# A change to a kernel

A Trainium2 kernel in raw Bass. Each change is traced through the code before it is run; then its result is given, and at the end why.

## The inputs

From the reference program:

~~~python
D_MODEL = 1024
BATCH = 1
SEQ = 1024
DEPTH = 2
DEC_BATCH = 8
DEC_SEQ = 8
PAST_LEN = 8192
PAGE_SIZE = 128
GLA_HEADS = 4
GLA_DK = 32
GLA_DV = 64
GLA_WIDTH = GLA_HEADS * GLA_DV
GLA_LOWRANK = 16
GLA_GATE_TAU = 16.0
GLA_CHUNK = 32
LRU_WIDTH = 256
LRU_BLOCKS = 4
LRU_BLOCK_W = LRU_WIDTH // LRU_BLOCKS
CONV_WIDTH = 4
LRU_C = 8.0
MLA_HEADS = 8
MLA_NOPE = 64
MLA_ROPE = 32
MLA_V = 64
MLA_WIDTH = MLA_HEADS * MLA_V
MLA_Q_LORA = 256
MLA_KV_LORA = 128
ROPE_THETA = 10000.0
ATTN_Q_BLOCK = 128
MIX_WIDTH = GLA_WIDTH + LRU_WIDTH + MLA_WIDTH
D_FF = -(-8 * D_MODEL // (3 * 256)) * 256
DEEPNORM_ALPHA = (2.0 * DEPTH) ** 0.25
DEEPNORM_BETA = (8.0 * DEPTH) ** -0.25
IN_SIZES = (GLA_HEADS * GLA_DK, GLA_HEADS * GLA_DK, GLA_WIDTH, GLA_WIDTH, GLA_LOWRANK,
            LRU_WIDTH, LRU_WIDTH, MLA_Q_LORA, MLA_KV_LORA, MLA_ROPE)
IN_COLS = sum(IN_SIZES)
kernel_name = 'hybrid_gla_rglru_mla_deepnorm_adaln_step'
~~~

The reference program's inputs, by name, type and shape:

~~~text
x_prompt: float32 [1, 1024, 1024]
x_sample: float32 [8, 8, 1024]
c_prompt: float32 [1, 1024]
c_sample: float32 [8, 1024]
state_gla: float32 [2, 8, 4, 32, 64]
state_lru: float32 [2, 8, 256]
state_conv: float32 [2, 8, 3, 256]
cache_ckv: float32 [2, 640, 128, 128]
cache_krope: float32 [2, 640, 128, 32]
page_table: int32 [8, 64]
ln_in_g: float32 [1024]
ln_in_b: float32 [1024]
w_ada: float32 [2, 1024, 6144]
b_ada: float32 [2, 6144]
w_in: float32 [2, 1024, 1712]
gla_w_gate: float32 [2, 16, 128]
gla_b_gate: float32 [2, 128]
gla_norm_g: float32 [2, 64]
lru_conv_w: float32 [2, 4, 256]
lru_conv_b: float32 [2, 256]
lru_w_a: float32 [2, 4, 64, 64]
lru_b_a: float32 [2, 256]
lru_w_x: float32 [2, 4, 64, 64]
lru_b_x: float32 [2, 256]
lru_lambda: float32 [2, 256]
mla_q_norm_g: float32 [2, 256]
mla_w_uq: float32 [2, 256, 8, 96]
mla_kv_norm_g: float32 [2, 128]
mla_w_uk: float32 [2, 128, 8, 64]
mla_w_uv: float32 [2, 128, 8, 64]
w_out: float32 [2, 1024, 1024]
ln1_g: float32 [2, 1024]
ln1_b: float32 [2, 1024]
ffn_w_gu: float32 [2, 1024, 5632]
ffn_w_down: float32 [2, 2816, 1024]
ln2_g: float32 [2, 1024]
ln2_b: float32 [2, 1024]
~~~

## The kernel

This version passes the check below. Parts that the changes do not touch are left out, as marked.

~~~python
from contextlib import ExitStack
import numpy as np
import concourse.bass as bass
from concourse import mybir
F32 = mybir.dt.float32
BF16 = mybir.dt.bfloat16
F32R = mybir.dt.float32r
I32 = mybir.dt.int32
ALU = mybir.AluOpType
ACT = mybir.ActivationFunctionType
AX = mybir.AxisListType
P = 128
D = 1024
KD = D // P
DEPTH = 2
# ... lines 16 to 19 left out
T = TP + TS
NBLK = 9
# ... lines 22 to 35 left out
ALPHA = (2.0 * DEPTH) ** 0.25
# ... lines 37 to 45 left out
Q_ADA, Q_LN1G, Q_LN1B, Q_LN2G, Q_LN2B = 0, 48, 56, 64, 72
Q_CW, Q_CB, Q_BA, Q_BX, Q_LAM, Q_N = 80, 88, 90, 92, 94, 96
M_SH1, M_SC1, M_G1, M_SH2, M_SC2, M_G2 = 0, 8, 16, 24, 32, 40
C_ID, C_GP, C_LP, C_MP, C_GS, C_LS, C_MS, C_BD = 0, 128, 388, 516, 644, 780, 844, 908
C_CM, C_ONE, C_SM, C_RT, C_RC, C_CS, C_RM, C_SEL, C_II, C_N = 1164, 1292, 1420, 1932, 2220, 3308, 3820, 3828, 3837, 3901
# ... lines 51 to 92 left out
def build(nc, a, out, n_phys):
    ctx = ExitStack()
    with ctx:
        base0 = -(-nc.sbuf_base // 64) * 64
        def at(name, off, shape, dt=F32):
            return nc.alloc_sbuf_tensor_at(name, shape, dt, offset=base0 + off)[:]
        o_xt, o_ht, o_c = 0, KD * T * 4, 2 * KD * T * 4
# ... lines 100 to 102 left out
        CST = at("consts", o_c, [P, C_N])
# ... lines 104 to 108 left out
        ADA = at("adaT", o, [P, 48, 9]); o += up(48 * 36)
        PRM = at("params", o, [P, Q_N]); o += up(Q_N * 4)
# ... lines 111 to 138 left out
        def bank(i, n=1):
            return PSUM[:, i:i + n, :].rearrange("p b x -> p (b x)")
# ... lines 141 to 144 left out
        def sem(name):
            s = held[-1].enter_context(nc.semaphore(name))
            taken.append(s.num)
            return s
# ... lines 149 to 172 left out
        def bc(ap, n):
            return ap.unsqueeze(len(ap.shape)).to_broadcast(list(ap.shape) + [n])
# ... lines 175 to 186 left out
        def row_norm(name, y_row, g_row, b_row, added, yc):
# ... lines 188 to 210 left out
            def finish(dve, lk, blk):
# ... lines 212 to 218 left out
                dve.scalar_tensor_tensor(y_row(blk)[0:n], y_row(blk)[0:n], RS[0:n, blk % 2, :], halves(b_row[0:n]),
                                         ALU.mult, ALU.add).then_inc(yc, 1)
# ... lines 221 to 223 left out
        def group_norm(name, zr, g_col, b_col, sh, sc, added, rows_at, back_psum):
# ... lines 225 to 289 left out
            def keep(eng, par, g, c):
# ... lines 291 to 294 left out
                affine(eng, XT[:, c, t0:t0 + w], back_psum(g, c)[:, 0:w], PRM[:, g_col + c:g_col + c + 1],
                       PRM[:, b_col + c:b_col + c + 1]).then_inc(xt[par], 1)
            def modulate(eng, par, g, t0, t1, one=None):
                eng.wait_ge(tb, KD * (g + 1))
                eng.wait_ge(xt[par], 4 * g + 4)
                for k in range(par, KD, 2) if one is None else (par + 2 * one,):
                    affine(eng, HT[:, k, t0:t1], XT[:, k, t0:t1], ADA[:, sc + k, 0:1],
                           ADA[:, sh + k, 0:1]).then_inc(md[par], 1)
            def params(dve):
                dve.tensor_scalar(PRM[:, g_col:g_col + 16], PRM[:, g_col:g_col + 16], ALPHA, None, ALU.mult).then_inc(xd, 1)
                dve.wait_ge(xd, 1)
            def samples(dve):
# ... lines 307 to 310 left out
                dve.tensor_tensor(hs, xs, bc(ADA[:, sc:sc + KD, 1:9], ST), ALU.mult).then_inc(pm, 1)
                dve.wait_ge(pm, 1)
                dve.tensor_tensor(hs, hs, bc(ADA[:, sh:sh + KD, 1:9], ST), ALU.add).then_inc(md[1], 1)
# ... lines 314 to 329 left out
        def modulate_samples(eng, done, sh, sc):
            for c in range(KD):
                hs = HT[:, c, TP:T].rearrange("p (b t) -> p b t", b=SB)
                xs = XT[:, c, TP:T].rearrange("p (b t) -> p b t", b=SB)
                eng.tensor_tensor(hs, xs, bc(ADA[:, sc + c, 1:9], ST), ALU.mult).then_inc(done, 1)
            eng.wait_ge(done, KD)
            for c in range(KD):
                hs = HT[:, c, TP:T].rearrange("p (b t) -> p b t", b=SB)
                eng.tensor_tensor(hs, hs, bc(ADA[:, sh + c, 1:9], ST), ALU.add).then_inc(done, 1)
# ... lines 339 to 355 left out
        def ada_vectors(eng, done, ps, m_0, m_1):
            eng.tensor_tensor(ADA[:, m_0:m_1], ps[:, m_0 * 9:m_1 * 9].rearrange("p (m n) -> p m n", n=9),
                              bc(PRM[:, Q_ADA + m_0:Q_ADA + m_1], 9), ALU.add).then_inc(done, 1)
# ... lines 359 to 364 left out
        def of(name, at=None):
            v = a[name] if name in a else out[name]
            names = "abcdefg"[:len(v.shape) - 1]
            return v[bass.ds(layer[0] if at is None else at, 1)].rearrange(f"o {' '.join(names)} -> (o {names[0]}) {' '.join(names[1:])}")
        layer = [None]
# ... lines 370 to 374 left out
        def ada_quarter(pe, acc, src, k):
            j = k % 4
            return pe.matmul(acc[32 * j:32 * j + 9], CTT[:, k, :], src, start=(k < 4), stop=(k >= 4))
# ... lines 378 to 380 left out
        AEV = at("ada_rows", (end - 1024) // 32 * 32, [P, 256])
        ADA_PAIRS, ADA_BLK = 24, 3
        def ada_row(m):
            return None if m < M_G1 else DEPTH - 1 - layer[0]
        def ada_load(eng, pairs, s_aw, s_aa, done=0):
            for q, p in list(enumerate(pairs))[done:]:
                if q >= NWA:
                    eng.wait_ge(s_aa, q - NWA + 1)
                eng.dma_start(WAN[q % NWA], of("w_ada", ada_row(2 * p))[2 * p:2 * p + 2].rearrange(
                    "m p k n -> p m k n")).then_inc(s_aw[q % NWA], 16)
        def ada_turn(pe, p):
            for m in (2 * p, 2 * p + 1):
                ins = pe.matmul(bank(7)[:, m * 9:m * 9 + 9], AEV[:, (m % 2) * P:(m % 2) * P + P],
                                CST[:, C_SEL:C_SEL + 9], start=True, stop=True)
            return ins
        def ada_pair(pe, pairs, q, s_aw, s_ac, s_aa):
            if q:
                pe.wait_ge(s_ac, q)
                ada_turn(pe, pairs[q - 1])
            pe.wait_ge(s_aw[q % NWA], 16 * (q // NWA + 1))
            for k in range(KD):
                ins = ada_quarter(pe, bank(6)[:, 0:256].rearrange("p (m n) -> p m n", m=2), WAN[q % NWA][:, :, k, :], k)
            ins.then_inc(s_aa, 1)
        def ada_keep(act, q, s_aa, s_ac):
            act.wait_ge(s_aa, q + 1)
            act.copy(AEV, bank(6)[:, 0:256]).then_inc(s_ac, 1)
# ... lines 407 to 418 left out
        assert o_b <= o_tokb - KD * CB * 4 and o_b1 + (KD - KB0) * CB * 4 <= end and o_b1 + KD * P * 4 <= end
        o_raw = (o_b1, o_in, o_in + KD * P * 4)
        o_thi = (o_small, o_in + 2 * KD * P * 4, o_in + 3 * KD * P * 4)
        WTR = [at(f"w_in_T_{i}", o, [P, KD, P]) for i, o in enumerate(o_raw)]
        WTL = [at(f"w_in_T_lo_{i}", o, [P, KD, P]) for i, o in enumerate(o_raw)]
        WTH = [at(f"w_in_T_hi_{i}", o, [P, KD, P]) for i, o in enumerate(o_thi)]
        KRN = at("kr_turned", o_small + KD * P * 4, [P, NBLK, ROPE])
        assert o_small + KD * P * 4 + NBLK * ROPE * 4 <= r1
        o = o_tokb - NBLK * CA * 4 - 2 * T * 4
        assert o >= o_bh
# ... lines 429 to 433 left out
        assert o <= o_tokb - NBLK * CA * 4
        o = o_xt
        XC = at("lru_xc", o, [P, 2, T]); o += up(2 * T * 4)
        o_lr = o
        LR = at("lru_r", o, [P, 2, T]); o += up(2 * T * 4)
        o_li = o
        LI = [at(f"lru_i_{c}", o + c * T * 4, [P, T]) for c in range(2)]
        LV = [at(f"lru_inv_{c}", o + c * T * 4, [P, T]) for c in range(2)]
# ... lines 442 to 448 stand in the diff
        CVO = at("conv_new", o, [P, 2, 9, 3]); o += up(2 * 27 * 4 + 8)
        H0 = at("lru_h0", o, [P, 2, SB]); o += up(2 * SB * 4)
        HN = at("lru_hn", o, [P, 2, 9]); o += up(72 + 24)
        SPL = at("softplus", o, [P, 2, 2]); o += up(32)
        SP8 = at("softplus8", o, [P, 2]); o += up(32)
# ... lines 454 to 459 stand in the diff
        def stage_in():
            s_mm = sem("in_group_done")
# ... lines 462 to 480 stand in the diff
                return at_item[("T", j, 2)] + 1
            s_wb = [sem(f"w_in_B_{k}_in") for k in range(KD)]
            s_wa, s_wt, s_p = sem("w_in_A_in"), [sem(f"w_in_T_{i}_in") for i in range(3)], sem("params_in")
            s_hh, s_hl, s_bh, s_bl, s_ah, s_al, s_th, s_tl = (sem(x) for x in (
                "in_h_rounded", "in_h_rest", "w_B_rounded", "w_B_rest", "w_A_rounded", "w_A_rest", "w_T_rounded", "w_T_rest"))
# ... lines 486 to 491 stand in the diff
            def wbh(k):
# ... lines 493 to 496 left out
            gx = GX.rearrange("p b x -> p (b x)")
            def was_read(eng, g):
                eng.wait_ge(s_ev[reader(g)], rank[g])
            with nc.Block() as block:
                @block.sync
                def _(sp):
                    for k in range(KD):
                        sp.dma_start(WBR[:, k], of("w_in_B")[:, k]).then_inc(s_wb[k], 16)
                    sp.dma_start(WAR, of("w_in_A")).then_inc(s_wa, 16)
                    sp.dma_start(PRM[:, 0:Q_ADA + M_G1], of("params")[:, 0:Q_ADA + M_G1]).then_inc(s_p, 16)
                    sp.dma_start(PRM[:, Q_ADA + M_G1:Q_ADA + 48],
                                 of("params", ada_row(M_G1))[:, Q_ADA + M_G1:Q_ADA + 48]).then_inc(s_p, 16)
                    sp.dma_start(PRM[:, Q_ADA + 48:Q_N], of("params")[:, Q_ADA + 48:Q_N]).then_inc(s_p, 16)
                    sp.dma_start(XKEPT, XT.rearrange("p k t -> p (k t)")).then_inc(s_xs, 16)
                    sp.wait_ge(s_xs, 16)
                    sp.dma_start(WG[0:LOWRANK], of("gla_w_gate")).then_inc(s_wg, 16)
                    sp.dma_start(WG[LOWRANK:LOWRANK + 1], of("gla_b_gate")).then_inc(s_wg, 16)
                    sp.dma_start(CVS, of("conv_state")).then_inc(s_li, 16)
                    sp.dma_start(WLRU, of("w_lru")).then_inc(s_li, 16)
                    sp.dma_start(H0, of("lru_state")).then_inc(s_li, 16)
# ... lines 517 to 522 stand in the diff
                            sp.wait_ge(s_mm, A_END)
                        else:
                            sp.wait_ge(s_mm, t_end(j - 3))
                        sp.dma_start(WTR[j % 3], of("w_in_T")[:, :, i * P:i * P + P]).then_inc(s_wt[j % 3], 16)
                        if j == 0:
                            sp.dma_start(GK, of("mla_kv_norm_g").partition_broadcast(P)).then_inc(s_mg, 16)
                            sp.dma_start(GQ, of("mla_q_norm_g").partition_broadcast(P)).then_inc(s_mg, 16)
                    sp.wait_ge(s_cv, 1)
                    sp.dma_start(of("conv_out"), CVO).then_inc(s_out, 16)
                    sp.wait_ge(s_hn, 1)
                    sp.dma_start(of("lru_out"), HN).then_inc(s_out, 16)
                    sp.wait_ge(s_out, 32)
                    sp.wait_ge(s_p, 48)
                @block.tensor
                def _(pe):
                    def part(g, k):
                        kind, i, n = items[g]
# ... lines 540 to 545 left out
                        wh, wl, w = (WAH[:, k, :], WAL[:, k, :], CA) if kind == "A" else (wbh(k), WBL[:, k, :], CB)
                        return three_passes(pe, bank(g % 8)[0:r, 0:w], HIN[:, k, t0:t0 + r], HIL[:, k, t0:t0 + r],
                                            wh, wl, first, last)
                    def glr_turned(g, x):
                        b0, b1 = GCHUNKS[x]
                        if x == 0:
                            was_read(pe, NBLK - 1)
                            was_read(pe, NBLK - 2)
                        for b in range(b0, b1):
                            n = rows(b)
                            ins = pe.transpose(bank(g % 8)[0:LOWRANK, (b - b0) * P:(b - b0) * P + n], TOKB[0:n, b, 0:LOWRANK],
                                               CST[0:n, C_ID:C_ID + n])
                        return ins
                    def glr_gate(g, x):
                        b0, b1 = GCHUNKS[x]
                        pe.wait_ge(s_wg, 32)
                        was_read(pe, at_item[("G", x, 0)])
                        for b in range(b0, b1):
                            n = rows(b)
# ... lines 565 to 570 stand in the diff
                        pe.wait_ge(s_xc, c + 1)
                        return pe.matmul(bank(g % 8)[:, 0:n], WLRU[:, w, c, :], XC[:, c, t0:t0 + n], start=True, stop=True)
                    for k in range(KD):
                        pe.wait_ge(s_hl, k + 1)
                        pe.wait_ge(s_bl, k + 1)
                        for g in range(8):
                            ins = part(g, k)
                            if k == KD - 1:
                                ins.then_inc(s_mm, 1)
                    for g in range(8, len(items)):
                        kind, i, n = items[g]
                        was_read(pe, g - 8)
                        if kind == "G":
                            ins = glr_turned(g, i)
                        elif kind == "W":
# ... lines 586 to 591 stand in the diff
                            for k in range(KD):
                                if kind == "A" and i == 0:
                                    pe.wait_ge(s_al, k + 1)
                                ins = part(g, k)
                        ins.then_inc(s_mm, 1)
                def read(eng, par, g):
                    def put(o, i, scale=None):
                        if scale is not None and par == 0:
                            return eng.mul(o, i, scale)
                        if scale is not None:
                            return eng.tensor_scalar(o, i, scale, None, ALU.mult)
                        return eng.copy(o, i) if par == 0 else eng.tensor_copy(o, i)
                    kind, i, n = items[g]
                    eng.wait_ge(s_mm, g + 1)
                    ps = bank(g % 8)
                    if kind == "A":
                        ins = put(TOKA[0:rows(i), i, :], ps[0:rows(i), 0:CA])
                    elif kind == "B":
                        ins = put(TOKB[0:rows(i), i, :], ps[0:rows(i), 0:CB])
                    else:
                        t0, w = GROUPS[n]
                        wp = min(t0 + w, TP) - t0
                        i = TSEQ[i]
                        if i == 0:
                            ins = put(GQT[:, t0:t0 + w], ps[:, 0:w], DK ** -0.5)
                        elif i == 1:
                            ins = put(GKT[:, t0:t0 + w], ps[:, 0:w])
                        else:
                            ins = put(LXP[:, i - 2, 3 + t0:3 + t0 + wp], ps[:, 0:wp])
                            if wp < w:
                                ins = put(LXS[:, i - 2, :, 3:3 + ST],
                                          ps[:, wp:w].rearrange("p (b t) -> p b t", b=SB))
                    ins.then_inc(s_ev[par], 1)
                @block.scalar
                def _(act):
# ... lines 627 to 630 left out
                    def latent_squares():
                        act.wait_ge(s_mz, 1)
                        was_read(act, NBLK - 1)
                        was_read(act, NBLK - 2)
# ... lines 635 to 642 left out
                    def glr_kept(g, x):
# ... lines 644 to 646 left out
                        act.wait_ge(s_mm, g + 1)
                        act.copy(GLT[0:LOWRANK, b0 * P:b0 * P + w], bank(g % 8)[0:LOWRANK, 0:w]).then_inc(s_ev[0], 1)
                    def log_gates():
                        act.wait_ge(s_p, 48)
                        lk(act.activation(SPL[:, 0, :], PRM[:, Q_LAM:Q_LAM + 2], ACT.Abs))
                        lk(act.activation(SPL[:, 0, :], SPL[:, 0, :], ACT.Exp, scale=-1.0))
                        for x, (b0, b1) in enumerate(GCHUNKS):
                            n, w = gate_rows(x)
                            g = at_item[("W", x, 0)]
                            act.wait_ge(s_mm, g + 1)
                            ins = act.activation(gx[0:n, b0 * P:b0 * P + w], bank(g % 8)[0:n, 0:w], ACT.Abs)
                        lk(ins)
                        for x, (b0, b1) in enumerate(GCHUNKS):
# ... lines 660 to 663 left out
                        for x, (b0, b1) in enumerate(GCHUNKS):
                            n, w = gate_rows(x)
                            v = gx[0:n, b0 * P:b0 * P + w]
                            act.activation(v, v, ACT.Ln, bias=1.0).then_inc(s_a, 1)
                        act.activation(SPL[:, 1, :], SPL[:, 0, :], ACT.Ln, bias=1.0).then_inc(s_sp, 1)
                    def silu():
                        act.wait_ge(s_z, 1)
                        was_read(act, A_END - 1)
                        was_read(act, A_END - 2)
                        act.activation(TOKA[:, :, 256:512], TOKA[:, :, 256:512], ACT.Silu).then_inc(s_sw, 1)
                    def sigmoid(g, c, k):
                        w, (t0, n) = k // 3, GROUPS[k % 3]
                        dst, b = ((LR[:, c], Q_BA), (LI[c], Q_BX))[w]
                        if c == 0 and k == 0:
                            was_read(act, at_item[("W", 2, 0)])
                        act.wait_ge(s_mm, g + 1)
                        act.activation(dst[:, t0:t0 + n], bank(g % 8)[:, 0:n], ACT.Sigmoid,
                                       bias=PRM[:, b + c:b + c + 1]).then_inc(s_ev[0], 1)
# ... lines 682 to 695 left out
                            act.activation(LV[c], LV[c], ACT.Exp, scale=-1.0).then_inc(s_lv, 1)
                    def root():
# ... lines 698 to 703 stand in the diff
                        act.wait_ge(s_mm, g + 1)
                        act.activation(LG[:, TSEQ[i] - 4, t0:t0 + w], bank(g % 8)[:, 0:w],
                                       ACT.Gelu_apprx_tanh).then_inc(s_ev[0], 1)
# ... lines 707 to 713 left out
                    for g, (kind, i, n) in enumerate(items):
                        if (kind, i) == ("A", 6):
# ... lines 716 to 718 left out
                        if reader(g) == 0:
                            if kind == "G":
# ... lines 721 to 726 stand in the diff
                                read(act, 0, g)
                        if (kind, i) == ("A", 2):
                            latent_squares()
                        if (kind, i) == ("A", 5):
# ... lines 731 to 738 left out
                def _(dve):
# ... lines 740 to 743 left out
                    def kr_rope():
                        v = CST[:, C_RT:C_RT + NBLK * 32].rearrange("p (b x) -> p b x", b=NBLK)
# ... lines 746 to 749 left out
                        was_read(dve, NBLK - 1)
                        was_read(dve, NBLK - 2)
# ... lines 752 to 756 left out
                        dve.tensor_tensor(k2, k2, KRS[:, 1], ALU.add)
# ... lines 758 to 768 left out
                    def gate_kept(g, x):
                        b0, b1 = GCHUNKS[x]
                        n, w = gate_rows(x)
                        gb = GB.rearrange("p b x -> p (b x)")
# ... lines 773 to 778 stand in the diff
                        lk(dve.tensor_tensor(SP8, SP8, SPL[:, 1, :], ALU.add))
                        lk(dve.tensor_scalar(SP8, SP8, LRU_C, None, ALU.mult))
                    def conv(c):
                        g = at_item[("T", c, 2)]
                        was_read(dve, g)
                        was_read(dve, g - 1)
                        dve.wait_ge(s_st, 1)
                        for sample in (False, True):
                            y, ys = XC[:, c, 0:TP], XC[:, c, TP:T].rearrange("p (b t) -> p b t", b=SB)
                            for kk in range(4):
                                w = PRM[:, Q_CW + 4 * c + kk:Q_CW + 4 * c + kk + 1]
                                x, xs = LXP[:, c, kk:kk + TP], LXS[:, c, :, kk:kk + ST]
                                o_, i_ = (ys, xs) if sample else (y, x)
                                if kk == 0:
                                    lk(dve.tensor_scalar(o_, i_, w, PRM[:, Q_CB + c:Q_CB + c + 1], ALU.mult, ALU.add))
                                else:
                                    ins = dve.scalar_tensor_tensor(o_, i_, w, o_, ALU.mult, ALU.add)
# ... lines 796 to 798 left out
                    def decay(c):
                        was_read(dve, at_item[("L", c, 2)])
# ... lines 801 to 805 left out
                    def scan(c):
# ... lines 807 to 813 left out
                        lk(dve.tensor_tensor(us, us, H0[:, c, :], ALU.add))
                        lk(dve.memset(as_, 0.0))
                        dve.tensor_tensor_scan(XC[:, c], an, u, 0.0, ALU.mult, ALU.add).then_inc(s_h, 1)
# ... lines 817 to 831 left out
                    for g, (kind, i, n) in enumerate(items):
                        if (kind, i) == ("A", 6):
                            split(0)
# ... lines 835 to 841 stand in the diff
                            latent_norms()
                        if (kind, i, n) == ("T", 0, 2):
                            softplus()
                            conv(0)
# ... lines 846 to 851 stand in the diff
                        if (kind, i, n) == ("T", 3, 2):
                            factors()
# ... lines 854 to 856 left out
                def _(pool):
# ... lines 858 to 863 left out
                    pool.wait_ge(s_mm, A_END)
# ... lines 865 to 875 left out
                    for j in range(2):
                        was_read(pool, at_item[("T", j, 2)])
                        was_read(pool, at_item[("T", j, 1)])
# ... lines 879 to 884 left out
                    for c in range(2):
                        was_read(pool, at_item[("L", c, 5)])
# ... lines 887 to 898 left out
        SSC = at("gla_sample_states", o, [P, SB, DV]); o += up(SB * DV * 4)
        Q2M = at("gla_q_by_seq", o, [P, SB, TS]); o += up(SB * TS * 4)
# ... lines 901 to 907 stand in the diff
            s_si, s_out, s_z, s_mx = sem("gla_states_in"), sem("gla_stored"), sem("gla_zeroed"), sem("lru_mixed")
            s_cum, s_cl, s_e, s_f, s_at_, s_am, s_o, s_u, s_uh, s_s, s_bd = (sem(x) for x in (
# ... lines 910 to 912 left out
                "gla_o_copied", "sample_factors", "gla_rms_sum", "gla_rms_root", "gla_gated", "gla_turned",
                "gla_turn_read_act", "gla_turn_read_dve"))
# ... lines 915 to 921 stand in the diff
            assert sum(PER_STEP) == len(pairs)
            def pairs_of(s):
# ... lines 924 to 928 left out
            with nc.Block() as block:
                @block.sync
                def _(sp):
                    ada_load(sp, pairs[:2], s_aw, s_aa)
                    sp.dma_start(SSC, of("gla_state")).then_inc(s_si, 16)
                    ada_load(sp, pairs, s_aw, s_aa, 2)
                    sp.wait_ge(s_s, SMP)
                    sp.dma_start(of("gla_prompt"), SR[:, 4 * SMP % 12]).then_inc(s_out, 16)
                    sp.wait_ge(s_s, NBLK)
                    sp.dma_start(of("gla_sample"), SSC).then_inc(s_out, 16)
# ... lines 939 to 950 left out
                def _(pe):
                    def cumulate(blk):
# ... lines 953 to 957 left out
                        pe.matmul(ps[:, 0:2 * n], GB[0:n, blk, :], CST[0:n, cg:cg + 2 * n], start=True, stop=True)
                        pe.matmul(ps[0:n, 2 * P:3 * P], CST[0:n, cl:cl + n], GB[0:n, blk, :], start=True, stop=True)
# ... lines 960 to 1035 left out
                    pe.wait_ge(s_ac, len(pairs))
                    ada_turn(pe, pairs[-1]).then_inc(s_at, 1)
# ... lines 1038 to 1115 left out
                def _(dve):
                    lk = chain(dve, "gla_dve")
                    dve.memset(bank(6)[:, 0:256], 0.0).then_inc(s_az, 1)
                    def first(blk):
# ... lines 1120 to 1130 left out
                        if blk == SMP:
# ... lines 1132 to 1134 left out
                            dve.tensor_tensor(K2M, K2[0:TS, blk % 2, :].unsqueeze(1).to_broadcast([TS, SB, P]),
                                              bc(CST[0:TS, C_RM:C_RM + SB], P), ALU.mult).then_inc(s_k2, 1)
# ... lines 1137 to 1153 left out
                    def states(blk):
                        dve.wait_ge(s_u, blk + 1)
                        x, ch = EX[:, blk % 2, 2], length(blk)
                        if blk == SMP:
# ... lines 1158 to 1160 left out
                            dve.tensor_tensor(SSC, SSC, bank(4).rearrange("p (b v) -> p b v", b=SB),
                                              ALU.add).then_inc(s_s, 1)
# ... lines 1163 to 1175 left out
                    def squares(i):
# ... lines 1177 to 1182 left out
                        dve.tensor_reduce(GS[:, H_GLA * b0:H_GLA * b1], x.rearrange("p b (h v) -> p (b h) v", h=H_GLA),
                                          AX.X, ALU.add).then_inc(s_n, 1)
# ... lines 1185 to 1222 left out
        HP = H // 2
# ... lines 1224 to 1243 left out
        def stage_mla_prompt():
# ... lines 1245 to 1260 left out
            QORD = (7, 0, 6, 1, 5, 2, 4, 3)
            def probs(i):
                return (PRS if i // 2 % 2 else PRL)[:, i % 2]
            items = [(hp, qb, f) for hp in range(HP) for qb in QORD for f in range(2)]
# ... lines 1265 to 1288 left out
            with nc.Block() as block:
                @block.sync
                def _(sp):
                    sp.dma_start(WUK0, of("mla_w_uk")[:, 0:4 * NOPE]).then_inc(s_inw, 16)
                    sp.dma_start(WUK1, of("mla_w_uk")[:, 4 * NOPE:8 * NOPE]).then_inc(s_inw, 16)
                    sp.dma_start(WUV, of("mla_w_uv")).then_inc(s_inv, 16)
                    sp.dma_start(WUQ, of("mla_w_uq")).then_inc(s_inq, 16)
                    kv, kr = TOKB[:, :, B_KV:B_KV + L], KRN
                    sp.dma_start(of("kr_prompt").rearrange("(b p) l -> p b l", p=P), kr[:, 0:SMP]).then_inc(s_out, 16)
                    sp.dma_start(of("kr_sample"), kr[0:TS, SMP, :]).then_inc(s_out, 16)
                    sp.dma_start(of("ckv_prompt").rearrange("(b p) l -> p b l", p=P), kv[:, 0:SMP]).then_inc(s_out, 16)
                    sp.dma_start(of("ckv_sample"), kv[0:TS, SMP, :]).then_inc(s_out, 16)
# ... lines 1301 to 1304 left out
                def _(pool):
# ... lines 1306 to 1312 left out
                    for n, i in enumerate(on_pool):
# ... lines 1314 to 1318 left out
                        pool.tensor_tensor(QT[64:96, s, t0:t0 + w], QT[64:96, s, t0:t0 + w],
                                           RTMP[64:96, 0:w], ALU.add).then_inc(s_rp, 1)
# ... lines 1321 to 1469 left out
                def _(act):
                    for g in t_act:
                        turned(act, act.copy, g).then_inc(s_ta, 1)
                    def read(i):
                        hp, j = order[i]
                        kind, n, f = proj[j]
                        act.wait_ge(s_pj, i + 1)
                        ps = bank(pbank(i))
                        if hp >= 2 and j == 0:
                            act.wait_ge(s_sc, (hp - 1) * PER)
                        if kind == "q":
                            t0, w = GROUPS[n]
                            ins = act.copy(QT[0:NOPE, 2 * (hp % 2) + f, t0:t0 + w], ps[0:NOPE, 0:w])
                        elif kind == "k":
                            ins = act.copy(KT[0:NOPE, 2 * (hp % 2), n * 512:n * 512 + 512], ps[0:NOPE, :])
                        else:
                            ins = act.copy(QLAT[:, :, 2 * hp + f, :], ps[:, 0:TS].rearrange("p (b t) -> p b t", b=SB))
                        ins.then_inc(s_pa, 1)
# ... lines 1488 to 1522 left out
                def _(dve):
# ... lines 1524 to 1527 left out
                    def read(i):
                        hp, j = order[i]
                        kind, n, f = proj[j]
                        if kind == "l":
                            return
                        dve.wait_ge(s_pj, i + 1)
                        ps = bank(pbank(i))
                        if hp >= 2 and j == 0:
                            dve.wait_ge(s_sc, (hp - 1) * PER)
                        if kind == "k":
                            dve.tensor_copy(KT[0:NOPE, 2 * (hp % 2) + 1, n * 512:n * 512 + 512],
                                            ps[NOPE:P, :]).then_inc(s_pd, 1)
                            return
                        t0, w = GROUPS[n]
                        s, x = 2 * (hp % 2) + f, on_pool.index(i)
                        if x:
                            dve.wait_ge(s_rp, x)
                        if hp >= 2 and n == 2:
                            dve.wait_ge(s_z, 2 + 2 * (hp - 1) + f)
                        dve.tensor_tensor(QT[64:96, s, t0:t0 + w], ps[64:96, 0:w],
                                          CST[64:96, C_RC + t0:C_RC + t0 + w], ALU.mult)
                        dve.tensor_tensor(RTMP[64:96, 0:w], ps[96:128, 0:w],
                                          CST[96:128, C_RC + t0:C_RC + t0 + w], ALU.mult).then_inc(s_pd, 1)
# ... lines 1551 to 1585 left out
                    dve.tensor_tensor(SNEW.rearrange("p b q -> p (b q)"), bank(7)[0:TS, :],
                                      CST[0:TS, C_SM:C_SM + 512], ALU.add).then_inc(s_nc, 1)
# ... lines 1588 to 1615 left out
        def stage_mla_sample():
# ... lines 1617 to 1637 left out
            with nc.Block() as block:
# ... lines 1639 to 1662 left out
                def _(pe):
# ... lines 1664 to 1738 left out
                    pe.transpose(bank(1)[:, 0:SB], HMX[:, 2, :], CST[0:SB, C_ID:C_ID + SB]).then_inc(s_fp, 1)
# ... lines 1740 to 1800 left out
                def _(dve):
# ... lines 1802 to 1806 left out
                    dve.tensor_tensor(SN2, SNEW, bc(NMR[0:TS, :, 0], TS), ALU.subtract).then_inc(s_nx, 1)
# ... lines 1808 to 1822 left out
                    def accumulate(s):
# ... lines 1824 to 1828 left out
                        dve.scalar_tensor_tensor(ACC[:, b, :], ACC[:, b, :], ALR[:, s:s + 1],
                                                 bank(7)[:, (s % 2) * L:(s % 2) * L + L], ALU.mult, ALU.add).then_inc(s_acc, 1)
# ... lines 1831 to 1862 left out
                    dve.tensor_tensor(ACC, ACC, bc(FND[:, 0, :], L), ALU.mult).then_inc(s_f, 1)
# ... lines 1864 to 1974 left out
        def stage_out_ffn():
            s_ow = [sem(f"w_out_{k}_in") for k in range(KD)]
            s_om, s_ev = sem("out_group_done"), sem("out_added")
# ... lines 1978 to 1990 left out
            def out_added(eng, blk):
                if blk in (0, 4):
                    eng.wait_ge(s_ev, 3 * KD if blk else KD)
# ... lines 1994 to 2006 left out
            with nc.Block() as block:
# ... lines 2008 to 2058 left out
                def _(pe):
# ... lines 2060 to 2087 left out
                    def products(m):
                        pb = m // NF
                        w = HALVES[pb][0][1]
                        for i in range(7):
                            j = 7 * m + i
                            if m == 0 and i == 0:
                                pe.wait_ge(s_ev, 3 * KD)
# ... lines 2095 to 2157 left out
                    for u in range(2 * KD):
                        pe.wait_ge(s_ev, u + 1 if u < 4 else KD + u - 3)
# ... lines 2160 to 2343 left out
                def _(dve):
# ... lines 2345 to 2422 left out
                    def step(m, i):
# ... lines 2424 to 2433 left out
                        if i == 1:
# ... lines 2435 to 2437 left out
                            dve.tensor_tensor(u2, p, u1, ALU.add).then_inc(s_u2, 1)
                            if m > m0:
                                acts_rest(m - 1)
                        if i == 2:
                            dve.wait_ge(s_u2, m + 1)
                            dve.tensor_tensor(u3, p, u2, ALU.add).then_inc(s_u3, 1)
                        if i == 3:
                            dve.wait_ge(s_u3, m + 1)
                            dve.tensor_tensor(UTS[:, 2:4, 0:w], p.unsqueeze(1).to_broadcast([P, 2, w]), UTS[:, 1:4:2, 0:w],
                                              ALU.add).then_inc(s_c22, 1)
                        if i == 4:
                            dve.tensor_tensor(u1, p, u1, ALU.add).then_inc(s_c11, 1)
                        if i == 5:
                            dve.wait_ge(s_c22, m + 1)
                            dve.tensor_tensor(u3, p, u3, ALU.add).then_inc(s_c21, 1)
                        if i == 6:
                            dve.wait_ge(s_c22, m + 1)
                            dve.tensor_tensor(u2, p, u2, ALU.add).then_inc(s_c12, 1)
# ... lines 2456 to 2502 left out
                    def residual_summed(q, ps, c, span):
# ... lines 2504 to 2507 left out
                        if q == QH:
                            dve.wait_ge(s_ev, 3 * KD)
# ... lines 2510 to 2622 left out
        def stage_start():
# ... lines 2624 to 2638 left out
            def keep(eng, g, f):
# ... lines 2640 to 2642 left out
                f(XT[:, c, t0:t0 + w], back_bank(g)[:, 0:w], PRM[:, Q_LN1G + c:Q_LN1G + c + 1],
                  PRM[:, Q_LN1B + c:Q_LN1B + c + 1]).then_inc((ea, ed)[g % 2], 1)
            with nc.Block() as block:
                @block.sync
                def _(sp):
                    sp.dma_start(CROW, a["c_rows"]).then_inc(s_cr, 16)
                    sp.dma_start(CST[:, 0:P], a["consts"][:, 0:P]).then_inc(s_id, 16)
                    sp.dma_start(PRM[:, Q_LN1G:Q_LN1G + 16], a["ln_in"]).then_inc(s_ln, 16)
# ... lines 2651 to 2653 left out
                    sp.dma_start(CST[:, C_SEL:C_N], a["consts"][:, C_SEL:C_N]).then_inc(s_sel, 16)
# ... lines 2655 to 2657 left out
                    sp.dma_start(PRM[:, Q_ADA:Q_ADA + 48], a["params"][DEPTH - 1, :, Q_ADA:Q_ADA + 48]).then_inc(s_ap, 16)
                    sp.dma_start(IBASE, a["idx_base"]).then_inc(s_pt, 16)
                    sp.dma_start(PT, a["page_of"]).then_inc(s_pt, 16)
                    sp.dma_start(CST[:, P:C_SEL], a["consts"][:, P:C_SEL]).then_inc(s_rest, 16)
# ... lines 2662 to 2732 left out
                def _(dve):
# ... lines 2734 to 2780 left out
                    dve.tensor_tensor(hs, xs, bc(ADA[:, M_SC1:M_SC1 + KD, 1:9], ST), ALU.mult).then_inc(pm, 1)
# ... lines 2782 to 2878 left out
~~~

## The check

Each version is built for the chip and then run in the instruction-level simulator with its race detector on. The run must end, and the outputs must be finite and agree with the reference within bounds. A version can fail by a data race, a semaphore race, a deadlock, NaN or inf, wrong values, a read of memory that it has not written, or a refusal by the build. The simulator fills memory that was never written with NaN and refuses most reads of bytes that still belong to an earlier tile. The race detector takes semaphore waits and drains, with what follows from them, as order. Queue order serves between TensorE's matmuls and transposes, except in the row-tile case below; on another engine it does not order a compute instruction's write after an earlier compute instruction's read, whatever the distance. It also counts as data races, when nothing orders them, two engines on one PSUM bank and 32-partition quadrant, reads included; two matmuls from different row tiles of one tiling mode into one bank and quadrant; and two Pool instructions in which different Q7 cores both read or both write the same 16 partitions, the cores being counted from each operand's start partition. A wait on an engine's compute instruction covers its earlier compute instructions. Most reads of SBUF or PSUM bytes last written under another tensor's name are refused, padding included.

## Change 1, to the kernel above

~~~diff
--- before.py
+++ after.py
@@ -442,7 +442,7 @@
         o += up(2 * T * 4)
         GB = at("log_forget", o, [P, NBLK, P]); o += up(NBLK * P * 4)
         GLT = at("glrT", o_lr, [LOWRANK + 1, T])
-        GX = at("gate_tmp", o_li, [P, NBLK, P])
+        GX = at("gate_tmp", o_lr + T * 4, [P, NBLK, P])
         LA = at("lru_a", o_lxp, [P, 2, T])
         WLRU = at("w_lru", o, [P, 2, 2, P]); o += up(4 * P * 4)
         CVS = at("conv_state", o, [P, 2, SB, 3]); o += up(2 * SB * 3 * 4)
@@ -454,6 +454,11 @@
         WG = at("gla_w_gate", o, [LOWRANK + 1, P]); o += up(P * 4)
         GN = at("gla_norm_g", o, [P, DV]); o += up(DV * 4)
         assert o <= o_xt + KD * T * 4
+        WAE = [at(f"w_ada_early_{i}", o, [P, 2, KD, P]) for i, o in enumerate((o_xt, o_lr + T * 4 + NBLK * P * 4))]
+        assert 2 * T * 4 >= 8 * KD * P and o_lr + T * 4 + NBLK * P * 4 + 8 * KD * P <= o_li + 2 * T * 4
+        NEARLY = 8
+        def first_pair():
+            return M_G1 // 2 if layer[0] == DEPTH - 1 else 0
         TSEQ = (2, 3, 0, 1, 4, 5)
         NT = len(TSEQ)
         GCHUNKS = [(0, 4), (4, 8), (8, NBLK)]
@@ -462,19 +467,30 @@
             s_mg, s_ms, s_mr, s_mz, s_mk, s_mn = (sem(x) for x in (
                 "mla_norms_in", "mla_squares_summed", "mla_root", "latent_rows_zeroed", "q_norm_scaled", "latents_normed"))
             s_ev = (sem("in_read_act"), sem("in_read_dve"))
-            items = [("B", b, 0) for b in range(NBLK)] + [("A", b, 0) for b in range(2)]
-            items += [("G", x, 0) for x in range(3)] + [("A", b, 0) for b in range(2, 5)]
-            items += [("W", x, 0) for x in range(3)] + [("A", b, 0) for b in range(5, NBLK)]
+            items = [("B", b, 0) for b in range(NBLK)]
+            for b in range(NBLK):
+                items += [("A", b, 0)]
+                if b == 1:
+                    items += [("G", x, 0) for x in range(3)]
+                if b == 4:
+                    items += [("W", x, 0) for x in range(3)]
+                if b >= 2:
+                    items += [("Q", b - 2, 0)]
+                if b >= 1:
+                    items += [("P", b - 1, 0)]
             for j in range(NT):
-                items += [("T", j, n) for n in range(3)]
+                for n in range(3):
+                    items += [("T", j, n)]
+                    if (j, n) == (0, 0):
+                        items += [("Q", NEARLY - 1, 0)]
                 if j in (1, 2):
                     items += [("L", j - 1, k) for k in range(6)]
             at_item = {x: g for g, x in enumerate(items)}
             def reader(g):
                 kind, i, n = items[g]
-                if kind in "GL" or kind == "T" and i >= 4:
+                if kind in "GLP" or kind == "T" and i >= 4:
                     return 0
-                return 1 if kind == "W" else (i + n if kind == "T" else i) % 2
+                return 1 if kind in "WQ" else (i + n if kind == "T" else i) % 2
             rank = [sum(reader(x) == reader(g) for x in range(g + 1)) for g in range(len(items))]
             B_END, A_END = NBLK, at_item[("A", NBLK - 1, 0)] + 1
             def t_end(j):
@@ -486,6 +502,7 @@
             s_xs, s_wg, s_li, s_out, s_g1, s_z, s_st, s_cv = (sem(x) for x in (
                 "residual_stored", "gate_weights_in", "lru_weights_in", "lru_stored", "glrT_ones", "gv_gg_zeroed",
                 "conv_state_placed", "conv_rows_kept"))
+            s_pw = [sem("w_ada_early_0_in"), sem("w_ada_early_1_in")]
             s_a, s_sp, s_xc, s_l, s_la, s_thn, s_ln, s_lv, s_lf, s_lq, s_ix, s_h, s_hn, s_sw = (sem(x) for x in (
                 "gate_abs_ln", "softplus_done", "xc_ready", "decay_log", "decay_exp", "lru_tanh", "lru_log", "lru_inverse",
                 "lru_factor", "lru_root", "lru_ix", "lru_h", "lru_last", "gate_silu"))
@@ -517,6 +534,13 @@
                     sp.dma_start(GN, of("gla_norm_g").partition_broadcast(P)).then_inc(s_li, 16)
                     for j in range(NT):
                         i = TSEQ[j]
+                        if j == 1:
+                            for q in range(NEARLY):
+                                m = 2 * (first_pair() + q)
+                                if q >= 2:
+                                    sp.wait_ge(s_mm, at_item[("P", q - 2, 0)] + 1)
+                                sp.dma_start(WAE[q % 2], of("w_ada", ada_row(m))[m:m + 2].rearrange(
+                                    "m p k n -> p m k n")).then_inc(s_pw[q % 2], 16)
                         if j == 0:
                             sp.wait_ge(s_mm, B_END)
                         elif j < 3:
@@ -565,6 +589,18 @@
                             ins = pe.matmul(bank(g % 8)[0:n, (b - b0) * P:(b - b0) * P + P], GLT[:, b * P:b * P + n], WG,
                                             start=True, stop=True)
                         return ins
+                    def ada_early(g, q):
+                        pe.wait_ge(s_pw[q % 2], 16 * (q // 2 + 1))
+                        acc = bank(g % 8)[:, 0:2 * P].rearrange("p (m n) -> p m n", m=2)
+                        for k in range(KD):
+                            ins = ada_quarter(pe, acc, WAE[q % 2][:, :, k, :], k)
+                        return ins
+                    def ada_early_turned(g, q):
+                        was_read(pe, at_item[("P", q, 0)])
+                        for m in range(2):
+                            ins = pe.matmul(bank(g % 8)[:, m * 9:m * 9 + 9], AEV[:, m * P:m * P + P],
+                                            CST[:, C_SEL:C_SEL + 9], start=True, stop=True)
+                        return ins
                     def lru_gate(g, c, k):
                         w, (t0, n) = k // 3, GROUPS[k % 3]
                         pe.wait_ge(s_li, 64)
@@ -586,6 +622,10 @@
                             ins = glr_gate(g, i)
                         elif kind == "L":
                             ins = lru_gate(g, i, n)
+                        elif kind == "P":
+                            ins = ada_early(g, i)
+                        elif kind == "Q":
+                            ins = ada_early_turned(g, i)
                         else:
                             if kind == "T" and n == 0:
                                 pe.wait_ge(s_tl, i + 1)
@@ -698,6 +738,11 @@
                         for c in range(2):
                             act.wait_ge(s_lf, c + 1)
                             act.activation(LR[:, c], LR[:, c], ACT.Sqrt).then_inc(s_lq, 1)
+                    def ada_rows(g, q):
+                        if q:
+                            act.wait_ge(s_mm, at_item[("Q", q - 1, 0)] + 1)
+                        act.wait_ge(s_mm, g + 1)
+                        act.copy(AEV, bank(g % 8)[:, 0:2 * P]).then_inc(s_ev[0], 1)
                     def gelu(g, i, n):
                         t0, w = GROUPS[n]
                         act.wait_ge(s_mn, 1)
@@ -721,6 +766,8 @@
                                 glr_kept(g, i)
                             elif kind == "L":
                                 sigmoid(g, i, n)
+                            elif kind == "P":
+                                ada_rows(g, i)
                             elif kind == "T" and i >= 4:
                                 gelu(g, i, n)
                             else:
@@ -773,6 +820,12 @@
                         dve.wait_ge(s_a, x + 1)
                         dve.scalar_tensor_tensor(gb[0:n, b0 * P:b0 * P + w], bank(g % 8)[0:n, 0:w], 0.0,
                                                  gx[0:n, b0 * P:b0 * P + w], ALU.min, ALU.subtract).then_inc(s_ev[1], 1)
+                    def ada_columns(g, q):
+                        m = 2 * (first_pair() + q)
+                        dve.wait_ge(s_p, 48)
+                        dve.wait_ge(s_mm, g + 1)
+                        dve.tensor_tensor(ADA[:, m:m + 2], bank(g % 8)[:, 0:18].rearrange("p (m n) -> p m n", n=9),
+                                          bc(PRM[:, Q_ADA + m:Q_ADA + m + 2], 9), ALU.add).then_inc(s_ev[1], 1)
                     def softplus():
                         dve.wait_ge(s_sp, 1)
                         lk(dve.tensor_scalar(SP8, PRM[:, Q_LAM:Q_LAM + 2], -1.0, 0.0, ALU.mult, ALU.max))
@@ -835,7 +888,12 @@
                         if kind == "T" and n == 0 and i + 1 < NT:
                             split(i + 1)
                         if reader(g) == 1:
-                            gate_kept(g, i) if kind == "W" else read(dve, 1, g)
+                            if kind == "W":
+                                gate_kept(g, i)
+                            elif kind == "Q":
+                                ada_columns(g, i)
+                            else:
+                                read(dve, 1, g)
                         if (kind, i) == ("A", 3):
                             kr_rope()
                         if (kind, i) == ("A", 7):
@@ -846,6 +904,9 @@
                         if (kind, i, n) == ("T", 1, 2):
                             conv(1)
                         if (kind, i, n) == ("T", 2, 1):
+                            if M_SC1 // 2 < first_pair() + NEARLY <= M_G1 // 2:
+                                dve.tensor_scalar(ADA[:, M_SC1:M_SC1 + 8, :], ADA[:, M_SC1:M_SC1 + 8, :], 1.0, 1.0 / ALPHA,
+                                                  ALU.add, ALU.mult)
                             decay(0)
                         if (kind, i, n) == ("T", 3, 0):
                             decay(1)
@@ -901,7 +962,7 @@
         K2M = at("gla_k_by_seq", o, [TS, SB, P]); o += up(SB * P * 4)
         GS = at("gla_rms", o, [P, NBLK * H_GLA]); o += up(NBLK * 16)
         assert o <= (end - 1024) // 32 * 32, (o, end)
-        ADA_PER_STEP = {24: (1, 2, 3, 3, 3, 3, 3, 3, 2, 1), 16: (1, 2, 2, 2, 2, 2, 2, 2, 1, 0)}
+        ADA_PER_STEP = {16: (1, 2, 2, 2, 2, 2, 2, 2, 1, 0), 8: (1, 1, 1, 1, 1, 1, 1, 1, 0, 0)}
         SQUARES_AT, RMS_AT, GATED_AT = (6, 9), (6, 9), (7, 10)
         TURN_BANK = (0, 1, 2, 4, 5, 6)
         def stage_gla():
@@ -915,7 +976,7 @@
             s_aw = [sem(f"w_ada_pair_{i}_in") for i in range(NWA)]
             s_aa, s_ac, s_at, s_av = sem("ada_rows_in_psum"), sem("ada_rows_kept"), sem("ada_turned"), sem("ada_ready")
             s_az = sem("ada_bank_zero")
-            pairs = range(M_G1 // 2 if layer[0] == DEPTH - 1 else 0, ADA_PAIRS)
+            pairs = range(first_pair() + NEARLY, ADA_PAIRS)
             PARTS = [(0, 4), (4, 7), (7, NBLK)]
             turns = [(c, b0, b1) for b0, b1 in PARTS for c in range(2)]
             PER_STEP = ADA_PER_STEP[len(pairs)]
~~~

### Trace

1. The hunks, in order.
 - Layout: `GX` moves from `o_li` to `o_lr + T*4`. `WAE[0]` sits at `o_xt` and `WAE[1]` at `o_lr + T*4 + NBLK*P*4`. `NEARLY = 8` and `first_pair()` are new.
 - Items: P (ada rows) and Q (turn) are interleaved among the A blocks, with Q7 after T(0,0). `reader` sends P to ACT and Q to DVE.
 - Two `s_pw` semaphores. SP loads eight pairs ahead of `j == 1`.
 - PE gets `ada_early` and `ada_early_turned`, with dispatch.
 - ACT gets `ada_rows`, which writes `AEV`. DVE gets `ada_columns`, which writes `ADA`, and a scale of SC1 at T(2,1).
 - `ADA_PER_STEP` and `pairs` shrink in the GLA stage.

2. Item numbers. B0-8 are 0-8; A0 9, A1 10, G 11-13, P0 14; A2 15, Q0 16, P1 17; A3 18, Q1 19, P2 20; A4 21, W 22-24, Q2 25, P3 26; A5 27, Q3 28, P4 29; A6 30, Q4 31, P5 32; A7 33, Q5 34, P6 35; A8 36, Q6 37, P7 38; T(0,0) 39, Q7 40, T(0,1) 41, T(0,2) 42; T1 43-45; L0 46-51; T2 52-54. `A_END` becomes 37.

3. Bytes. T = 1088, so one row of T is 4352 B. From `o_lr`, GLT is 0-4352, GX 4352-8960 and WAE[1] 8960-17152. LI ends at 17408. WAE[0] needs 8192 of XC's 8704. None of these overlap each other while live.

4. Can WAE be overwritten while live? XC is first written by `conv(0)`, which waits on ACT's read of item 42, so P6 (35) is over. LI[0] is written by `sigmoid` after an L item, so P7 (38) is over. GX under LR and LI[0]: `was_read(act, at_item[("W", 2, 0)])` covers DVE's last GX read. The loads follow `sp.wait_ge(s_xs, 16)`, so XT has been stored. Closed.

5. Load trips. q = 0 and 1 go at once; q = 2 waits for P0 (s_mm 15); q = 7 waits for P5 (33). PE asks for `16 * (q // 2 + 1)`: 16 at q = 0, 64 at q = 6, which is the fourth load on semaphore 0. Each reload follows the matmuls that consumed the previous load, so no two loads share a semaphore in flight. T0's weights are requested at `j == 0`, ahead of these waits. No cycle through SP.

6. Could W stall everything? DVE's `gate_kept` at 22 needs `s_a` from `log_gates`. PE first needs that W0 read at item 30 (30 - 8 = 22). Items 25-29 need reads of 17-21 and of P2 and P3, all on ACT or earlier on DVE. ACT reaches A5 after P3 without DVE's W reads. The call itself is on a left-out line, but no printed wait closes a cycle.

7. Unwritten PSUM rows: `ada_early` writes only rows 32j to 32j+8, yet ACT copies all 128 rows of columns 0:256. The GLA stage zeroes bank 6 first; here nothing does. P items use banks 6, 1, 4, 2, 5, 0, 3, 6. Each was filled over 128 rows by B0-B7, whose rows exceed 256 columns (16 + 256 + 128 + 32 at least), so stale data is finite. `C_SEL` is used the same way in `ada_turn`, so finite rows outside the selected ones drop out. On accumulation, the Trainium skill's PSUM page puts the clear at bank × quadrant; `start=(k < 4)` opens each quadrant once. Closed.

8. AEV: ACT rewrites it for pair q after s_mm shows Q(q-1) done; PE reads it after `was_read` of P q. `of("w_ada", ada_row(m))[m:m + 2]` is the indexing of `ada_load`. Whether the space at `end - 1024` is free in this stage rests on left-out offsets.

9. ADA: layer 0 covers m 0-15, layer 1 m 16-31; biases follow `s_p` at 48. The SC1 scale at item 53 reads DVE's own write from item 40. Is that ordered? PE's item 53 waited for DVE's read of item 45, and DVE waited for s_mm 54, so yes. The condition 4 < 8 <= 8 holds for layer 0 only. Lengths of pairs are 16 and 8, and the new tuples sum to 16 and 8.

10. Relative indices into `items`. `NBLK - 1` and `NBLK - 2` still name B8 and B7. `conv` uses T(c,2) and g-1: 42/41 and 45/44, still T items. `silu` has `was_read(act, A_END - 1)` and `was_read(act, A_END - 2)`. Before, the last two items below `A_END` were A8 (ACT) and A7 (DVE), so the pair covered both engines. Now `A_END - 1` is 36, A8, but `A_END - 2` is 35, P6. `reader(35)` is 0, so both waits are on `s_ev[0]`, ACT's own.

11. What does that leave open? `act.activation(TOKA[:, :, 256:512], TOKA[:, :, 256:512], ACT.Silu)` reads and rewrites all nine blocks. A7's block is written by DVE in `read` at item 33, counted on `s_ev[1]`. Does another chain carry it? ACT after A8 holds s_mm 37; PE's item 36 waited for item 28 on DVE, which is before 33. Items 37-40 wait for 29-32. Only item 41 waits for item 33, so an ACT that has not yet seen s_mm 42 has no order against DVE's copy of A7. The call of `silu` is left out. Before the change its printed waits asked for exactly the last two A reads, the need of a call just after A8; a call after T(0,2) would be covered by accident.

12. Weighing: loads, banks, AEV reuse and the ADA scale close on printed lines. The one printed guard that changed meaning is `A_END - 2`: the DVE-written block 7 of TOKA loses its wait against Silu on ACT. The forecast is a data race on TOKA, less than certain because the call site is left out.

Verdict before the run: it fails with a data race (chance of passing: 38 in 100).

### Result

The version failed with a data race.

~~~text
RaceCondition: Single-core race (core 0)
READ(gv_gg_72) without proper synchronization with prior op WRITE(gv_gg_72) which is DVE instruction #143, but this READ is only synchronized with DVE instructions through #142.
Prior Instruction I-2206 : DVE TensorCopy wait:S[in_group_done]>=34 out=[dt.float32@gv_gg_72_set+3584:[[4608, 128], [1, 512]]] in=[dt.float32@psum_set+512:[[4096, 128], [1, 512]]]  update:S[in_read_dve]++1
Current Instruction I-2023 : ACT Activation wait:S[in_read_act]>=19 out=[dt.float32@gv_gg_72_set+256:[[4608, 128], [512, 9], [1, 256]]] in=[dt.float32@gv_gg_72_set+256:[[4608, 128], [512, 9], [1, 256]], 0, 1, 0] func=ActivationFunctionType.Silu  update:S[gate_silu]++1
~~~

## Trying a fix

Step 11 found it. The write is DVE's `read` of A7, item 33, hence `in_group_done` >= 34 and offset +3584, block 7. Silu on ACT carries `in_read_act` >= 19, the rank of P6, item 35, which `A_END - 2` now names; A7 must be named directly.

~~~diff
--- before.py
+++ after.py
@@ -710,5 +710,5 @@
                         act.wait_ge(s_z, 1)
                         was_read(act, A_END - 1)
-                        was_read(act, A_END - 2)
+                        was_read(act, at_item[("A", NBLK - 2, 0)])
                         act.activation(TOKA[:, :, 256:512], TOKA[:, :, 256:512], ACT.Silu).then_inc(s_sw, 1)
                     def sigmoid(g, c, k):
~~~

The wait moves to `s_ev[1]` at the rank of item 33, while `A_END - 1` still names A8, so both engines' copies into TOKA precede Silu. DVE reaches item 33 without needing Silu on any printed line, so no cycle is expected. The other relative indices of step 10, `NBLK - 1`, `NBLK - 2` and those of `conv`, still name B or T items. What remains is whether `AEV` is free in this stage and whether left-out GLA code scales SC1 a second time; either could show now. Chance of passing: 77 in 100.

The patched version passed the check.

The run confirms that a wait on item 33 orders DVE's copy of A7 before Silu; the patched version was not run on a chip. The patch cures the fault, adds no more order than the in-place pass needs and keeps the whole change. `A_END` is defined as `at_item[("A", NBLK - 1, 0)] + 1`, so `A_END - 1` names A8 whatever is inserted; only `A_END - 2` depended on which item stands before A8. The pass also answers the forecast's doubts about left-out lines, as far as the check reaches.

## Why change 1 failed

The rule is the message's: a read needs synchronization with the prior write, and a wait on ACT's own semaphore gives none against DVE. In the starting kernel A8 and A7 were adjacent in `items`, so the two lines of `silu()` waited on one read of each engine. The Trainium skill's architecture overview calls unsynchronized concurrent access a real hazard, so a chip could apply Silu to block 7 before the copy lands; not run.

The trace in hindsight. The forecast before the first run was right. Steps 10 and 11 decided it, and both hold.

The place where `silu` is called, left open in steps 11 and 12, is settled in effect: ACT reaches it without an order after DVE's copy of A7. The exact call site stays unprinted. Step 6 rested partly on the left-out call of `log_gates`, and step 8 left the offsets of `AEV` open. The patched version keeps both, and the check accepts them. No second fault showed.

To carry over. When a change interleaves new entries into a work list, resolve every relative index such as `A_END - 2` to the entry it now names. Then check which engine's semaphore that entry waits on.
